# A change to a kernel

A Trainium2 kernel in raw Bass. Each change is traced through the code before it is run; then its result is given, and at the end why.

## The inputs

From the reference program:

~~~python
D_MODEL = 1024
BATCH = 1
SEQ = 512
DEPTH = 2
CHUNK = 64
EPS = 1e-6
N_EVEN = (DEPTH + 1) // 2
N_ODD = DEPTH // 2
A_WIDTH = 512
A_BLOCKS = 8
A_BLOCK = A_WIDTH // A_BLOCKS
CONV_WIDTH = 4
RG_C = 8.0
B_HEADS = 8
B_HEAD_DIM = 64
B_WIDTH = B_HEADS * B_HEAD_DIM
LEFT_CHUNKS = 8
BAND = LEFT_CHUNKS + 1
REL_CLIP = 256
AB_IN = 2 * A_WIDTH + 3 * B_WIDTH
AB_MIX = A_WIDTH + B_WIDTH
C_HEADS = 8
C_DK = 128
C_DV = 128
C_WIDTH = C_HEADS * C_DK
C_IN = 2 * C_HEADS * C_DK + 2 * C_HEADS * C_DV
N_GROUPS = 4
EXPERTS_PER_GROUP = 8
N_EXPERTS = N_GROUPS * EXPERTS_PER_GROUP
TOP_K = 2
D_EXPERT = 512
MOE_BLOCK = 128
kernel_name = "hybrid_rglru_chunkattn_hgrn2_hmoe"
_drawn_inputs = setup_inputs
def setup_inputs(seed: int = 0) -> dict:
    key = jax.random.key(seed)
    ks = jax.random.split(key, 24)
    def nrm(k, shape, scale):
        return jax.random.normal(k, shape, jnp.float32) * scale
    u = jax.random.uniform(ks[11], (N_EVEN, A_WIDTH), jnp.float32, minval=0.9, maxval=0.999)
    log_a = jnp.log(u) / RG_C
    rg_lambda = log_a - jnp.log(-jnp.expm1(log_a))
    return {
        "x": nrm(ks[0], (BATCH, SEQ, D_MODEL), 1.0),
        "norm_mix_g": 1.0 + nrm(ks[1], (DEPTH, D_MODEL), 0.02),
        "norm_ffn_g": 1.0 + nrm(ks[2], (DEPTH, D_MODEL), 0.02),
        "norm_final_g": 1.0 + nrm(ks[3], (D_MODEL,), 0.02),
        "ab_w_in": nrm(ks[4], (N_EVEN, D_MODEL, AB_IN), D_MODEL ** -0.5),
        "ab_conv_w": nrm(ks[5], (N_EVEN, CONV_WIDTH, A_WIDTH), CONV_WIDTH ** -0.5),
        "ab_conv_b": nrm(ks[6], (N_EVEN, A_WIDTH), 0.01),
        "rg_w_a": nrm(ks[7], (N_EVEN, A_BLOCKS, A_BLOCK, A_BLOCK), A_BLOCK ** -0.5),
        "rg_b_a": nrm(ks[8], (N_EVEN, A_WIDTH), 0.01),
        "rg_w_x": nrm(ks[9], (N_EVEN, A_BLOCKS, A_BLOCK, A_BLOCK), A_BLOCK ** -0.5),
        "rg_b_x": nrm(ks[10], (N_EVEN, A_WIDTH), 0.01),
        "rg_lambda": rg_lambda,
        "attn_rel_bias": nrm(ks[12], (N_EVEN, B_HEADS, 2 * REL_CLIP + 1), 0.1),
        "ab_w_out": nrm(ks[13], (N_EVEN, AB_MIX, D_MODEL), AB_MIX ** -0.5),
        "c_w_in": nrm(ks[14], (N_ODD, D_MODEL, C_IN), D_MODEL ** -0.5),
        "c_lb_logits": nrm(ks[15], (N_ODD + 1, C_WIDTH), 0.5),
        "c_norm_g": 1.0 + nrm(ks[16], (N_ODD, C_HEADS * C_DV), 0.02),
        "c_w_out": nrm(ks[17], (N_ODD, C_HEADS * C_DV, D_MODEL), (C_HEADS * C_DV) ** -0.5),
        "moe_router_group": nrm(ks[18], (DEPTH, D_MODEL, N_GROUPS), D_MODEL ** -0.5),
        "moe_router_expert": nrm(ks[19], (DEPTH, D_MODEL, N_EXPERTS), D_MODEL ** -0.5),
        "moe_w_gate": nrm(ks[20], (DEPTH, N_EXPERTS, D_MODEL, D_EXPERT), D_MODEL ** -0.5),
        "moe_w_up": nrm(ks[21], (DEPTH, N_EXPERTS, D_MODEL, D_EXPERT), D_MODEL ** -0.5),
        "moe_w_down": nrm(ks[22], (DEPTH, N_EXPERTS, D_EXPERT, D_MODEL), D_EXPERT ** -0.5),
    }
def setup_inputs(seed=0):
    import zlib
    import numpy as np
    out = dict(_drawn_inputs(seed))
    spreads = {}
    factors = {'norm_final_g': 8.991, 'rg_b_a': 22.563, 'rg_b_x': 5.039, 'c_norm_g': 3.296}
    for name, (base, spread) in spreads.items():
        noise = np.random.default_rng([zlib.crc32(name.encode()), seed]).standard_normal(out[name].shape)
        drawn = base * np.exp(spread * noise) if base else spread * noise
        out[name] = __import__('jax').numpy.asarray(drawn.astype(out[name].dtype))
    for name, factor in factors.items():
        out[name] = (out[name] * factor).astype(out[name].dtype)
    return out
~~~

## The kernel

This version passes the check below. Parts that the changes do not touch are left out, as marked.

~~~python
from contextlib import ExitStack
import numpy as np
import concourse.bass as bass
from concourse import mybir
ALU = mybir.AluOpType
ACT = mybir.ActivationFunctionType
AX = mybir.AxisListType
F32 = mybir.dt.float32
U32 = mybir.dt.uint32
I32 = mybir.dt.int32
P = 128
D = 1024
T = 512
NT = T // P
NC = D // P
EPS = 1e-6
HEADS_B = 8
AW = 512
CONV = 4
CLIP = 256
HEADS_C = 8
LEVELS = 7
NG, NPG = 4, 8
NE = NG * NPG
F = 512
FC = F // P
CAP = 56
ROW = 64
BURST = 4
BLOCKS = -(-T // CAP)
LATE = 4
PAIRS = LATE // 2
NS = NE - LATE
PICK = 4
# ... lines 35 to 40 stand in the diff
class Banks:
    def __init__(self, count):
        self.uses = [0] * count
        self.jobs = {}
    def add(self, job, bank):
        self.jobs[job] = (bank, self.uses[bank])
        self.uses[bank] += 1
class Steps:
    def __init__(self, eng, sem):
        self.eng, self.sem, self.base, self.n = eng, sem, 0, 0
    def then(self, ins):
        self.n += 1
        ins.then_inc(self.sem, 1)
        self.eng.wait_ge(self.sem, self.base + self.n)
def trunk(nc, x, cols, final_g, ab_w_in, rg_w_a, rg_w_x, bias_rev, ab_w_out, c_w_in, c_w_out, router,
          w_gate, w_up, w_down, out):
    with ExitStack() as ctx:
        def sb(name, shape, dt=F32):
            return ctx.enter_context(nc.sbuf_tensor("sb_" + name, shape, dt))
        def sem(name):
            return ctx.enter_context(nc.semaphore(name))
        h = sb("h", [P, NT, D])
        ident = sb("ident", [P, P])
        tri = sb("tri", [P, P])
        ones = sb("ones", [P, P])
        iota = sb("iota", [P, ROW])
        gkey = sb("gkey", [P, NG])
        ekey = sb("ekey", [P, NE])
        tokval = sb("tokval", [P, 2, NT])
        tables = sb("tables", [P, LEVELS * P + T])
        masks = tables[:, 0:LEVELS * P].rearrange("p (a b) -> p a b", a=LEVELS)
        keep = tables[:, LEVELS * P:]
        vec = sb("vec", [P, sum(n for _, n in COLS)])
        rt = sb("rt", [P, 2, NC, NG + NE])
        fg = sb("fg", [P, 2, NC])
        eps_t = sb("eps_t", [P, 1])
        warm = sb("warm", [P, 1])
        ss = sb("ss", [P, 5, NT])
        std = sb("std", [P, 5, NT])
        rstd = sb("rstd", [P, 5, NT])
        ring = sb("ring", [P, SLOTS, SLOT])
# ... lines 82 to 120 left out
        def slots(first, count):
            return ring[:, first:first + count, :].rearrange("p a b -> p (a b)")
# ... lines 123 to 128 left out
        xh = ring[:, 8, :].rearrange("p (t d) -> p t d", t=NT)
        xs = ring[:, 5, :].rearrange("p (t d) -> p t d", t=NT)
# ... lines 131 to 145 left out
                         ("pen", (NG,))])
        me = carve(low, [("xgT", (2, NC, PICK * CAP))])
        me.update(carve(high, [("sel", (NT, PICK * ROW)), ("rows", (2, D)), ("hT", (FC * CAP,)), ("silu", (F,)),
                               ("hrow", (F,)), ("tab", (3, NE)), ("B", (2, NT, NE))]))
        me.update(carve(low[:, 2 * NC * PICK * CAP:], [("A", (2, NT, CAP))]))
        me.update(carve(high[:, NT * PICK * ROW + D:], [("spread", (NT, NE))]))
        fin_g = tables[:, 0:D]
        fin_c = ring[:, 0, D:2 * D]
        hg = ring[:, 3, :].rearrange("p (t d) -> p t d", t=NT)
        more_slots = EXPERT_SLOTS[(NS + 1) % 3]
        xh2 = ring[:, 6, :].rearrange("p (t d) -> p t d", t=NT)
        junk2 = me["sel"].rearrange("p a b -> p (a b)")
        late_sel = me["rows"][:, 0, :].rearrange("p (i t s) -> p i t s", i=PAIRS, t=NT)
        late_pick = low[:, 0:PAIRS * T].rearrange("p (i t) -> p i t", i=PAIRS)
        hT_odd = low[:, PAIRS * T:PAIRS * T + FC * CAP]
        diag = low[:, PAIRS * T + FC * CAP:PAIRS * T + FC * CAP + 2 * P].rearrange("p (k t) -> p k t", k=2)
        def late_rows(e):
            return me["rows"][ROW * (e % 2):ROW * (e % 2) + ROW, 1 - (e - NS) // 2, :]
        def inner(e):
            return hT_odd if e >= NS and e % 2 else me["hT"]
        zeros = high[:, 1024:1024 + D]
        def yrow(t):
            return ring[:, (2, 8)[t // 2], (t % 2) * 2 * D:(t % 2 + 1) * 2 * D].rearrange("p (k d) -> p k d", k=2)
        filled = [sem(f"filled{b}") for b in range(8)]
        drained = [sem(f"drained{b}") for b in range(8)]
        ring_in = [sem(f"ring_in{s}") for s in range(SLOTS)]
        x_in = [sem(f"x_in{t}") for t in range(NT)]
        vec_in, diag_in, router_in, final_in = (sem(n) for n in ("vec_in", "diag_in", "router_in", "final_in"))
        rtab_in, rtab_full, rtab_out, strip_ready = (sem(n) for n in ("rtab_in", "rtab_full", "rtab_out",
                                                                      "strip_ready"))
        strip_in = [sem(f"strip_in{j}") for j in range(4)]
        made, dve_made, diag_zero, eps_made = (sem(n) for n in ("made", "dve_made", "diag_zero", "eps_made"))
        dve_step, pool_step = sem("dve_step"), sem("pool_step")
        lam_in, lam_exp, cl_ready, lb_in, lb_exp = (sem(n) for n in ("lam_in", "lam_exp", "cl_ready", "lb_in",
                                                                     "lb_exp"))
        ss_ready, std_ready, rstd_ready, xh_ready, h_ready = (sem(n) for n in ("ss_ready", "std_ready", "rstd_ready",
                                                                               "xh_ready", "h_ready"))
        out_ready, out_stored = [sem(f"out_ready{t}") for t in range(NT)], sem("out_stored")
        h_made = sem("h_made")
        zero_made, zero_out = sem("zero_made"), sem("zero_out")
        gu_half = sem("gu_half")
        late_ready, fin_ready, hg_ready = sem("late_ready"), sem("fin_ready"), [sem(f"hg_ready{t}") for t in range(NT)]
        xc_ready, rg_x, rg_a, rg_t, rg_m2, rg_m, gelu_in, gelu_t, ya_ready = (
            sem(n) for n in ("xc_ready", "rg_x", "rg_a", "rg_t", "rg_m2", "rg_m", "gelu_in", "gelu_t", "ya_ready"))
        prob_exp, prob_ready = sem("prob_exp"), sem("prob_ready")
        (f_ready, kk_ready, lf_ready, b_ready, sgg_ready, e_sub, e_exp, qk_ready, eb_ready, dl_sub, dl_exp, qe_ready,
         kh_ready, osq_ready, rs_ready, y_ready) = (
            sem(n) for n in ("f_ready", "kk_ready", "lf_ready", "b_ready", "sgg_ready", "e_sub", "e_exp", "qk_ready",
                             "eb_ready", "dl_sub", "dl_exp", "qe_ready", "kh_ready", "osq_ready", "rs_ready",
                             "y_ready"))
        (route_in, route_exp, one_hot, sel_ready, slots_hot, table_ready, flag_ready, router_scaled) = (
            sem(n) for n in ("route_in", "route_exp", "one_hot", "sel_ready", "slots_hot", "table_ready",
                             "flag_ready", "router_scaled"))
        ov_done = sem("more_done")
        moving = sem("moving")
        turning = sem("turning")
        silu_ready, half_out = sem("silu_ready"), sem("half_out")
        scattered = [sem(f"scattered{j}") for j in range(2)]
        yrow_in = [sem(f"yrow_in{t}") for t in range(NT)]
        rsum_ready, act_step = sem("rsum_ready"), sem("act_step")
        ov = [{k: sem(f"more{l}_{k}") for k in ("w", "pe", "dve", "act", "idx", "sel", "scatter", "tab", "tabpe",
                                                "step")} for l in range(2)]
        bk = Banks(8)
        NA = HEADS_B // 2 * NT
        FIRST = (6, 0)
        def moe_bank(l, k):
            return (FIRST[l] + k) % 8
        def plan_norm(n):
            for t in range(NT):
                for half in range(2):
                    bk.add(("xt", n, t, half), (2 * t + half) % 8)
        def plan_moe(l):
            for nb in range(2):
                for t in range(NT):
                    bk.add(("out", l, t, nb), moe_bank(l, 4 * nb + t))
            for t in range(NT):
                for half in range(2):
                    bk.add(("xt", 2 * l + 1, t, half),
                           moe_bank(l, 2 * (t % 2) + half if t < NT - 1 else 6 - half))
                bk.add(("lg", l, t), moe_bank(l, 4 + t % 2))
                bk.add(("pos", l, t), moe_bank(l, 4 + t % 2))
            bk.add(("tab", l), moe_bank(l, 6))
# ... lines 228 to 230 left out
            for e in range(NE):
                bk.add(("gu", l, e), moe_bank(l, 3 if e >= NS and e % 2 else 7))
                bk.add(("ht", l, e), moe_bank(l, 4))
                bk.add(("dn", l, e), moe_bank(l, {NS + 1: 2, NS + 3: 7}.get(e, 5)))
# ... lines 235 to 258 left out
        plan_norm(2)
        for H in range(HEADS_C + 2):
            for k in range(4):
                if H < HEADS_C:
                    bk.add(("c", H, k), k)
                if k == 0 and H >= 2:
                    bk.add(("o", H - 2), 7)
                if k == 1 and H >= 2:
                    bk.add(("osum", H - 2), 6)
                if 1 <= H <= HEADS_C:
                    for L in (2 * k, 2 * k + 1):
                        bk.add(("lev", H - 1, L), 4 + L % 2)
                    if k == 1:
                        bk.add(("khT", H - 1), 6)
                    if k == 2:
                        bk.add(("dst", H - 1), 6)
        plan_moe(1)
        def wait_full(eng, job):
            b, n = bk.jobs[job]
            eng.wait_ge(filled[b], n + 1)
        def wait_drained(eng, job):
            b, n = bk.jobs[job]
            eng.wait_ge(drained[b], n + 1)
        def drains(ins, job):
            ins.then_inc(drained[bk.jobs[job][0]], 1)
        def bank(job):
            return ps[bk.jobs[job][0]]
        loads = [0] * SLOTS
        w0_in, w1_in, e_in = [], [], []
        def place(lst, s):
            loads[s] += 1
            lst.append((s, loads[s]))
        for i in range(7):
            place(w0_in, i % 3)
        for l in range(2):
            if l == 1:
                for i in range(HEADS_C + 2):
                    place(w1_in, (0, 2, 1)[i % 3])
# ... lines 297 to 303 stand in the diff
            return w.rearrange("a (p c) n -> (a p) (c n)", p=P)
        def wblock(s, n):
            return ring[:, s, :].rearrange("p (c n) -> p c n", c=n)
        block = ctx.enter_context(nc.Block())
        @block.sync
        def _(sp):
            for t in range(NT):
                sp.dma_start(xs[:, t, :], x[0, t * P:(t + 1) * P, :]).then_inc(x_in[t], 16)
            def w0_load(i):
                s, _ = w0_in[i]
                src = ab_w_in[0][:, i * 512:(i + 1) * 512] if i < 5 else \
                    ab_w_out[0][:, (i - 5) * 512:(i - 4) * 512]
                sp.dma_start(wblock(s, NC), src.rearrange("(c p) n -> p c n", p=P)).then_inc(ring_in[s], 16)
            w0_load(0)
            w0_load(1)
            sp.wait_ge(diag_zero, 2)
            for dst, src in ((m0["wa"], rg_w_a), (m0["wx"], rg_w_x)):
                for par in range(2):
                    sp.dma_start(dst[64 * par:64 * par + 64, :, 64 * par:64 * par + 64],
                                 src[0, par::2].rearrange("n c d -> c n d")).then_inc(diag_in, 16)
            w0_load(2)
            sp.dma_start(m0["rtab"][0:HEADS_B, 255:639], bias_rev[:, 0:384]).then_inc(rtab_in, 16)
            sp.wait_ge(rtab_full, 2)
            sp.dma_start(bias_d, m0["rtab"][0:HEADS_B, :]).then_inc(rtab_out, 16)
            sp.wait_ge(rtab_out, 16)
            def strip(hd):
                if hd >= 4:
                    wait_drained(sp, ("S", NT * (hd // 2 - 2) + NT - 1, hd % 2))
                sp.dma_start(m0["strip"][:, hd % 4, :],
                             bass.AP(tensor=bias_d.tensor, offset=hd * 640, ap=[[1, P], [1, T]])
                             ).then_inc(strip_in[hd % 4], 16)
            for hd in range(4):
                strip(hd)
            sp.wait_ge(zero_made, 1)
            for l in range(2):
                sp.dma_start(y_d[l].rearrange("(a p) d -> p a d", p=P),
                             zeros.unsqueeze(1).broadcast_to([P, 2 * NT, D])).then_inc(zero_out, 16)
            row = 2 * NC * (NG + NE)
            width, ffn_at = cols.shape[1], 2 * NC
            for a in range(NC):
                part = slice(16 * a, 16 * a + 16)
                for l in range(2):
                    sp.dma_start(rt[part, l, :, :], bass.AP(
                        tensor=router.tensor, offset=(l * NC + a) * (NG + NE),
                        ap=[[NC * row, 16], [row, NC], [1, NG + NE]])).then_inc(router_in, 16)
                    sp.dma_start(fg[part, l, :], bass.AP(
                        tensor=cols.tensor, offset=ffn_at + l * NC + a,
                        ap=[[NC * width, 16], [width, NC]]), allow_slow_non_contiguous=True).then_inc(router_in, 16)
            last_of = [("xa", 3), ("ga", 3), ("q", 3), ("k", 3), ("v", 3)]
            for i in range(3, 7):
                wait_full(sp, last_of[i - 3])
                w0_load(i)
            for hd in range(4, HEADS_B):
                strip(hd)
# ... lines 358 to 363 stand in the diff
                    wait_full(sp, ("O", NA - 1))
                    for e, part in ((0, 0), (0, 1), (0, 2), (1, 0), (1, 1), (1, 2), (2, 2)):
                        weight_load(l, e, part)
                    for part in range(2):
                        wait_full(sp, ("out", l, NT - 1, part))
                        weight_load(l, 2, part)
                else:
                    wait_full(sp, ("c", HEADS_C - 1, 3))
                    weight_load(l, 2, 0)
                    sp.wait_ge(y_ready, HEADS_C)
                    weight_load(l, 1, 0)
                    weight_load(l, 1, 1)
                    sp.dma_start(fin_g, final_g[None, :].broadcast_to([P, D])).then_inc(final_in, 16)
                    wait_full(sp, ("out", l, NT - 1, 0))
                    weight_load(l, 1, 2)
                    wait_full(sp, ("out", l, NT - 1, 1))
                    weight_load(l, 2, 1)
                    weight_load(l, 2, 2)
                for half in range(2):
                    if half == 0:
# ... lines 384 to 393 stand in the diff
                    wait_full(sp, ("gu", l, e - 3))
                    weight_load(l, e, 0)
# ... lines 396 to 409 stand in the diff
                o = ov[l]
                with sp.If(more > 0):
                    with sp.Fori(0, NE) as e:
                        srcs = [by_partition(w[l, bass.ds(e, 1)]) for w in (w_gate, w_up, w_down)]
                        sp.wait_ge(o["pe"], e * (4 * (BLOCKS - 1)) + 1)
                        for s, src in zip(more_slots, srcs):
                            sp.dma_start(ring[:, s, :], src).then_inc(o["w"], 16)
                    sp.wait_ge(o["pe"], NE * 4 * (BLOCKS - 1) + 1)
            def rows_back(l):
                sp.wait_ge(ov_done, l + 1)
                back = y_d[l].rearrange("(k t p) d -> t p k d", k=2, t=NT)
                for t in range(NT):
                    wait_full(sp, ("gu" if t < 2 else "dn", l, NS + 1))
                    sp.dma_start(yrow(t), back[t]).then_inc(yrow_in[t], 16)
            moe_loads(0)
            more_loads(0)
            rows_back(0)
            for i, (s, _) in enumerate(w1_in):
                if i == 1:
                    sp.wait_ge(h_ready, 4)
                if i == 2:
                    wait_full(sp, ("dn", 0, NE - 1))
                if i >= 3:
                    wait_full(sp, ("c", i - 3, 3))
                if i < HEADS_C:
                    sp.dma_start(ring[:, s, :], c_w_in[i]).then_inc(ring_in[s], 16)
                else:
                    nb = i - HEADS_C
                    sp.dma_start(wblock(s, NC), c_w_out[0][:, nb * 512:(nb + 1) * 512]
                                 .rearrange("(c p) n -> p c n", p=P)).then_inc(ring_in[s], 16)
                if i == 3:
                    sp.wait_ge(h_ready, 2 * (NT - 1))
                    wait_drained(sp, ("add", 0, NT - 1, 1))
                    for part in range(3):
                        weight_load(1, 0, part)
            moe_loads(1)
            more_loads(1)
            rows_back(1)
# ... lines 448 to 452 left out
        def _(pe):
# ... lines 454 to 460 left out
            def turn_rows(n, tiles=range(NT)):
                for t in tiles:
                    pe.wait_ge(xh_ready, n // 2 * NT + t + 1)
                    src = xh if n == 0 else xh2
                    for half in range(2):
                        job = ("xt", n, t, half)
                        dst = opens(job)
                        for c in range(4):
                            mm = nc.tensor.transpose(dst[:, c * P:(c + 1) * P],
                                                     src[:, t, (half * 4 + c) * P:(half * 4 + c + 1) * P], ident[:])
                        fills(mm, job)
            def xT_ready(n, tiles=range(NT)):
                for t in tiles:
                    for half in range(2):
                        wait_drained(pe, ("xt", n, t, half))
            def out_part(l, block, y, t, nb, c):
                s, k = block
                job = ("out", l, t, nb)
                if c == 0:
                    pe.wait_ge(ring_in[s], 16 * k)
                    opens(job)
                mm = nc.tensor.matmul(bank(job)[:], y[:, c, t * P:(t + 1) * P], wblock(s, NC)[:, c, :],
                                      start=(c == 0), stop=(c == NC - 1))
                if c == NC - 1:
                    fills(mm, job)
            def out_proj(l, blocks, y, begun):
                n = 2 * l + 1
                for t in range(NT):
                    for c in range(begun[0][t], NC):
                        out_part(l, blocks[0], y, t, 0, c)
                for t in range(NT):
                    for c in range(begun[1][t], NC):
                        out_part(l, blocks[1], y, t, 1, c)
                        if t > 0 and c == 1:
                            turn_raw(l, t - 1)
                        if t > 0 and c == 3:
                            logits(l, t - 1)
                    if t > 0:
                        positions(l, t - 1)
                pick_first(l, 0, range(0, 4))
                turn_raw(l, NT - 1)
# ... lines 502 to 509 stand in the diff
                n = 2 * l + 1
                for nb in range(2):
                    wait_drained(pe, ("out", l, t, nb))
                for half in range(2):
                    job = ("xt", n, t, half)
                    dst = opens(job)
                    for c in range(4):
                        mm = nc.tensor.transpose(dst[:, c * P:(c + 1) * P], h_cols(t, half * 4 + c), ident[:])
                    fills(mm, job)
            def logits(l, t):
                if t == 0:
                    pe.wait_ge(router_scaled, 2)
                for half in range(2):
                    wait_drained(pe, ("xt", 2 * l + 1, t, half))
                dst = opens(("lg", l, t))
                for c in range(NC):
                    mm = nc.tensor.matmul(dst[:, 0:NG + NE], hx["hT"][:, c, :], rt[:, l, c, :],
                                          start=(c == 0), stop=(c == NC - 1))
                fills(mm, ("lg", l, t))
            def positions(l, t):
                pe.wait_ge(one_hot, l * NT + t + 1)
                dst = opens(("pos", l, t))
                mm = nc.tensor.matmul(dst[:, 0:NE], tri[:], hx["M"][:, t, :], start=True, stop=(t == 0))
                if t > 0:
                    mm = nc.tensor.matmul(dst[:, 0:NE], ones[:], hx["S"][:, t - 1, :], start=False, stop=True)
                fills(mm, ("pos", l, t))
            def pick_first(l, t, cs=range(NC)):
                pe.wait_ge(sel_ready, (l * (NE // PICK + 3)) + t + 1)
                for c in cs:
                    if t == 0 and c % 2 == 0:
                        opens(("pick", l, 0, c // 2))
                    dst = bank(("pick", l, 0, c // 2))
                    mm = nc.tensor.matmul(dst[:, (c % 2) * PICK * CAP:(c % 2 + 1) * PICK * CAP], h_cols(t, c),
                                          hx["sel"][:, t, :], start=(t == 0 and c % 2 == 0),
                                          stop=(t == NT - 1 and c % 2 == 1))
                    if t == NT - 1 and c % 2 == 1:
                        fills(mm, ("pick", l, 0, c // 2))
# ... lines 547 to 557 left out
            def proj0(i, name):
                s, k = w0_in[i]
                pe.wait_ge(ring_in[s], 16 * k)
# ... lines 561 to 571 left out
            def scores(n):
                pair, i = n // NT, n % NT
# ... lines 574 to 577 left out
                N = (i + 1) * P
                cuts = [0, N] if N < 3 * P else [0, N // 2, N]
                for a, b in zip(cuts, cuts[1:]):
                    for z in range(2):
                        part = slice(64 * z, 64 * z + 64)
                        if a == 0:
                            opens(("S", n, z))
                        mm = nc.tensor.matmul(bank(("S", n, z))[:, a:b], m0["q"][part, pair, i * P:(i + 1) * P],
                                              m0["k"][part, pair, a:b], start=True, stop=True)
# ... lines 587 to 597 left out
            def values(n):
                pair, i = n // NT, n % NT
# ... lines 600 to 605 left out
                for kt in range(i + 1):
                    for z in range(2):
                        hd = 2 * pair + z
# ... lines 609 to 650 left out
            def gate_up(l, slots, j, q, cs=range(NC), k=7):
                dst = ps[moe_bank(l, k)]
                for c in cs:
# ... lines 654 to 657 left out
            def turn_hidden(l):
                for c in range(FC):
# ... lines 660 to 662 left out
            def down(l, slots, cs=range(FC), k=5, src=me["hT"]):
                dst = ps[moe_bank(l, k)]
                for c in cs:
                    for z in range(2):
                        mm = nc.tensor.matmul(dst[64 * z:64 * z + CAP, :], src[:, c * CAP:(c + 1) * CAP],
                                              wblock(slots[2], FC)[:, c, z * 512:(z + 1) * 512],
                                              start=(c == 0), stop=(c == FC - 1))
                return mm
            def slot_table(l):
                pe.wait_ge(slots_hot, l + 1)
                dst = opens(("tab", l))
                nc.tensor.matmul(dst[:, 256:256 + NE], ones[:], hx["S"][:, NT - 1, :], start=True, stop=True)
                for i in range(2 * NT):
                    mm = nc.tensor.matmul(dst[0:CAP, 0:NE], me["A"][:, i // NT, i % NT, :],
                                          me["B"][:, i // NT, i % NT, :], start=(i == 0), stop=(i == 2 * NT - 1))
                fills(mm, ("tab", l))
            def expert(l, e):
                g, q = e // PICK, e % PICK
                three = EXPERT_SLOTS[e % 3]
                for s, k in e_in[l * NE + e][0:2]:
                    pe.wait_ge(ring_in[s], 16 * k)
                opens(("gu", l, e))
                if e == 0:
                    for b in range(4):
                        wait_drained(pe, ("pick", l, 0, b))
                        mm = gate_up(l, three, 0, 0, (2 * b, 2 * b + 1))
                        if b == 1:
                            mm.then_inc(gu_half, 1)
                else:
                    if q == 0:
                        for b in range(4):
                            wait_drained(pe, ("pick", l, g, b))
                    mm = gate_up(l, three, g % 2, q)
                fills(mm, ("gu", l, e))
                if e == 1:
                    slot_table(l)
                pick(l, g + 1, q, range(0, 5))
                wait_drained(pe, ("gu", l, e))
                opens(("ht", l, e))
                pe.sem_inc(turning, 1)
                fills(turn_hidden(l), ("ht", l, e))
                pick(l, g + 1, q, range(5, 8))
                s, k = e_in[l * NE + e][2]
                pe.wait_ge(ring_in[s], 16 * k)
                wait_drained(pe, ("ht", l, e))
# ... lines 708 to 716 stand in the diff
                    fills(mm, ("gu", l, e))
            def last_turn(l, e):
                wait_drained(pe, ("gu", l, e))
                opens(("ht", l, e))
# ... lines 721 to 729 stand in the diff
                if cs[-1] == FC - 1:
                    fills(mm, ("dn", l, e))
            def last_experts(l):
                a, b, c, d = range(NS, NE)
                for n in range(4):
                    wait_drained(pe, ("pick", l, NS // PICK, n))
                last_gate_up(l, a, range(0, 8))
                last_gate_up(l, b, range(0, 4))
                last_turn(l, a)
                last_gate_up(l, b, range(4, 8))
                last_down(l, a, range(0, 3))
                last_turn(l, b)
                last_down(l, a, range(3, 4))
                last_down(l, b, range(0, 4))
                more_blocks(l)
# ... lines 745 to 757 stand in the diff
                for i in range(PAIRS):
                    dst = opens(("gt", l, i))
                    for t in range(NT):
                        mm = nc.tensor.transpose(dst[:, t * P:(t + 1) * P], late_sel[:, i, t, :], ident[:])
                    fills(mm, ("gt", l, i))
            def late_add(l, i, t):
                for e in (NS + 2 * i, NS + 2 * i + 1):
                    wait_drained(pe, ("dn", l, e))
                wait_drained(pe, ("gt", l, i))
                for nb in range(2):
                    job = ("add", l, t, nb)
                    if i == 0:
                        opens(job)
                    mm = nc.tensor.matmul(bank(job)[:], late_pick[:, i, t * P:(t + 1) * P],
                                          me["rows"][:, 1 - i, nb * 512:(nb + 1) * 512], start=(i == 0),
                                          stop=(i == PAIRS - 1 and t < NT - 1))
                    if i == PAIRS - 1 and t < NT - 1:
                        fills(mm, job)
            def add_rows(l, t):
                pe.wait_ge(late_ready, 2 * l + 2)
                pe.wait_ge(yrow_in[t], 16 * (l + 1))
                for nb in range(2):
                    for k in range(2):
                        mm = nc.tensor.matmul(bank(("add", l, t, nb))[:], diag[:, k, :],
                                              yrow(t)[:, k, nb * 512:(nb + 1) * 512], start=False, stop=(k == 1))
                    fills(mm, ("add", l, t, nb))
            def more_blocks(l):
                pe.wait_ge(flag_ready, l + 1)
                more = pe.value_load(flag[0:1, l:l + 1], min_val=0, max_val=1)
                o, per_e = ov[l], BLOCKS - 1
                with pe.If(more > 0):
                    wait_drained(pe, ("dn", l, NS + 1))
                    pe.sem_inc(o["pe"], 1)
                    with pe.Fori(0, per_e) as b:
                        pe.wait_ge(o["tab"], b * 2 + 1)
                        for i in range(2 * NT):
                            mm = nc.tensor.matmul(ps[moe_bank(l, 6)][0:CAP, 0:NE], me["A"][:, i // NT, i % NT, :],
                                                  me["B"][:, i // NT, i % NT, :], start=(i == 0), stop=(i == 2 * NT - 1))
# ... lines 796 to 814 left out
            def moe(l):
                pick_first(l, 3)
                for e in range(NS):
# ... lines 818 to 825 left out
            def proj1(H, k):
                s, n = w1_in[H]
                if k == 0:
                    pe.wait_ge(ring_in[s], 16 * n)
                w = ring[:, s, :].rearrange("p (c k n) -> p c k n", c=NC, k=4)
# ... lines 831 to 914 left out
        def _(act):
# ... lines 916 to 938 left out
            def take_turned(n, t):
                for half in range(2):
                    job = ("xt", n, t, half)
                    wait_full(act, job)
                    for c in range(4):
                        k = half * 4 + c
# ... lines 945 to 1011 left out
            for n in range(NA + 1):
                if n < NA:
                    N = (n % NT + 1) * P
# ... lines 1015 to 1019 left out
                if n >= 1:
                    q = n - 1
                    N = (q % NT + 1) * P
# ... lines 1023 to 1027 left out
            def silu(l, e):
                wait_full(act, ("gu", l, e))
                if e > 0:
                    wait_drained(act, ("gu", l, e - 1))
                A(me["silu"][64:64 + CAP, :], bank(("gu", l, e))[0:CAP, :], ACT.Silu).then_inc(silu_ready, 1)
            def act_expert(l, e):
                silu(l, e)
                wait_full(act, ("dn", l, e))
                if e >= 2:
                    act.wait_ge(scattered[e % 2], 16 * (l * (NS // 2) + e // 2))
                A(half_row(me["rows"][0:CAP, e % 2, :], 0), chunked(ps[moe_bank(l, 5)][0:CAP, :]), ACT.Copy
                  ).then_inc(half_out, 1)
            def keep_rows(l, e, nb):
                wait_full(act, ("dn", l, e))
                return A(half_row(late_rows(e), nb), chunked(bank(("dn", l, e))[64 * nb:64 * nb + ROW, :]), ACT.Copy)
            def last_experts(l):
                a, b, c, d = range(NS, NE)
                silu(l, a)
                silu(l, b)
                act.wait_ge(scattered[1], 16 * (l + 1) * (NS // 2))
# ... lines 1048 to 1059 left out
                drains(keep_rows(l, d, 1), ("dn", l, d))
# ... lines 1061 to 1071 left out
            def moe(l):
                mixer_end(l)
                for e in range(NS):
# ... lines 1075 to 1147 left out
        def _(pool):
# ... lines 1149 to 1194 left out
            def moe(l):
                pool.wait_ge(table_ready, l + 1)
                pool.wait_ge(zero_out, 32)
                for e in range(NS):
                    wait_drained(pool, ("dn", l, e))
                    scatter_rows(l, e % 2, ri[:, e:e + 1]).then_inc(scattered[e % 2], 16)
                for j in range(2):
                    pool.wait_ge(scattered[j], 16 * (l + 1) * (NS // 2))
# ... lines 1203 to 1269 left out
            wait_full(pool, ("gu", 1, NS + 1))
            g.tensor_copy(fin_c.rearrange("p (c q) -> p c q", c=NC), chunked(fin_g)).then_inc(fin_ready, 1)
        @block.vector
        def _(dve):
# ... lines 1274 to 1284 left out
            def turned_rows(n, t):
                gain = at["mix_g"]
                for half in range(2):
                    job = ("xt", n, t, half)
                    c0 = (n // 2) * NC + half * 4
                    wait_full(dve, job)
                    drains(v.tensor_tensor(xT[:, half * 4:half * 4 + 4, t * P:(t + 1) * P],
# ... lines 1292 to 1447 left out
            for n in range(NA + 3):
                if n < NA:
                    pair, N = n // NT, (n % NT + 1) * P
                    for z in range(2):
                        strip = 2 * (pair % 2) + z
                        if n % NT == 0:
                            dve.wait_ge(strip_in[strip], 16 * (pair // 2 + 1))
                            v.memset(m0["strip"][64:128, strip, T - 64:T], -1e30).then_inc(strip_ready, 1)
                            dve.wait_ge(strip_ready, 2 * pair + z + 1)
# ... lines 1457 to 1462 left out
                if 1 <= n <= NA:
                    q = n - 1
                    N = (q % NT + 1) * P
# ... lines 1466 to 1471 left out
                if n >= 3:
                    q = n - 3
                    pair, i = q // NT, q % NT
                    wait_full(dve, ("O", q))
                    drains(v.tensor_copy(m0["y"][:, 4 + pair, i * P:(i + 1) * P][:, ::-1], bank(("O", q))[:, 0:P]),
# ... lines 1477 to 1480 left out
            def take_pick(l, g, b):
                job = ("pick", l, g, b)
                wait_full(dve, job)
                if g >= 2 and b == 0:
                    wait_full(dve, ("gu", l, (g - 1) * PICK - 1))
# ... lines 1486 to 1525 left out
            def hidden_rows(l, k=7):
                return v.tensor_tensor(me["hrow"][0:CAP, :].rearrange("p (c q) -> p c q", c=FC),
                                       chunked(me["silu"][64:64 + CAP, :], FC), chunked(ps[moe_bank(l, k)][64:64 + CAP, :], FC),
                                       ALU.mult)
            def dve_expert(l, e):
# ... lines 1531 to 1534 left out
                drains(hidden_rows(l), ("gu", l, e))
                wait_full(dve, ("ht", l, e))
                if e > 0:
                    wait_full(dve, ("dn", l, e - 1))
                drains(v.tensor_copy(me["hT"], ps[moe_bank(l, 4)][:, 0:FC * CAP]), ("ht", l, e))
# ... lines 1540 to 1550 left out
                if e >= 2:
                    dve.wait_ge(scattered[e % 2], 16 * (l * (NS // 2) + e // 2))
                drains(v.tensor_copy(half_row(me["rows"][0:CAP, e % 2, :], 1), chunked(ps[moe_bank(l, 5)][64:64 + CAP, :])),
                       ("dn", l, e))
                if q == PICK - 1 and g + 2 < NE // PICK:
                    selections(l, g + 2)
            def last_hidden(l, e):
                dve.wait_ge(silu_ready, l * NE + e + 1)
                wait_full(dve, ("ht", l, e - 1))
                drains(hidden_rows(l, 3 if e % 2 else 7), ("gu", l, e))
            def last_turned(l, e):
                wait_full(dve, ("ht", l, e))
                wait_full(dve, ("dn", l, e - 2 if e >= NS + 2 else NS - 1))
                drains(v.tensor_copy(inner(e), ps[moe_bank(l, 4)][:, 0:FC * CAP]), ("ht", l, e))
            def keep_rows(l, e):
                dve.wait_ge(half_out, l * NE + e + 1)
                drains(v.tensor_copy(half_row(late_rows(e), 1), chunked(bank(("dn", l, e))[64:64 + ROW, :])), ("dn", l, e))
            def last_experts(l):
                a, b, c, d = range(NS, NE)
                last_hidden(l, a)
                last_turned(l, a)
                dve.wait_ge(scattered[0], 16 * (l + 1) * (NS // 2))
# ... lines 1573 to 1575 left out
                dve.wait_ge(scattered[1], 16 * (l + 1) * (NS // 2))
# ... lines 1577 to 1587 left out
            def late_gates(l):
                for i in range(LATE):
                    for k, dst in ((0, late[:, i, :]), (1, late[:, LATE, :])):
                        st.then(v.scalar_tensor_tensor(out=dst.unsqueeze(2), in0=me["B"][:, k, :, NS + i:NS + i + 1],
# ... lines 1592 to 1594 left out
            def late_selections(l):
                for i in range(LATE):
                    for t in range(NT):
                        ins = v.tensor_scalar(late_sel[:, i // 2, t, ROW * (i % 2):ROW * (i % 2) + ROW], iota[:],
                                              slot_key[:, t, NS + i:NS + i + 1], late[:, i, t:t + 1],
                                              ALU.is_equal, ALU.mult)
                return ins
            def more_blocks(l):
# ... lines 1603 to 1606 left out
                with dve.If(more > 0):
                    dve.wait_ge(o["pe"], 1)
                    for j in range(2):
                        dve.wait_ge(scattered[j], 16 * (l + 1) * (NS // 2))
# ... lines 1611 to 1627 left out
                    with dve.Fori(0, NE) as e:
                        for b in range(per_e):
# ... lines 1630 to 1646 left out
                            v.tensor_copy(me["hT"], ps[moe_bank(l, 4)][:, 0:FC * CAP]).then_inc(o["dve"], 1)
# ... lines 1648 to 1677 left out
            def moe(l):
# ... lines 1679 to 1681 left out
                for e in range(NS):
# ... lines 1683 to 1799 left out
def kernel(**inputs):
# ... lines 1801 to 1815 left out
    feeds = {
# ... lines 1817 to 1819 left out
        "w_gate": a["moe_w_gate"], "w_up": a["moe_w_up"], "w_down": a["moe_w_down"],
# ... lines 1821 to 1832 left out
~~~

## The check

Each version is built for the chip and then run in the instruction-level simulator with its race detector on. The run must end, and the outputs must be finite and agree with the reference within bounds. A version can fail by a data race, a semaphore race, a deadlock, NaN or inf, wrong values, a read of memory that it has not written, or a refusal by the build. The simulator fills memory that was never written with NaN and refuses most reads of bytes that still belong to an earlier tile.

## Change 1, to the kernel above

~~~diff
--- before.py
+++ after.py
@@ -35,6 +35,7 @@
 OFF = float(1 << 20)
 SLOTS, SLOT = 9, 8 * 512
 EXPERT_SLOTS = ((3, 4, 5), (6, 7, 1), (2, 0, 8))
+HALVES = ((3, 0), (3, 1), (NE - 2, 0), (NE - 2, 1), (NE - 1, 0), (NE - 1, 1), (NE - 1, 2))
 GELU_A, GELU_B = 0.044715, 0.7978845608028654
 COLS = [("mix_g", 2 * NC), ("ffn_g", 2 * NC), ("conv_w", 4 * CONV), ("conv_b", 4), ("b_a", 4), ("b_x", 4),
         ("lam", 4), ("lb0", 8), ("lb1", 8), ("norm_g", 8)]
@@ -297,7 +298,7 @@
             for e in range(NE):
                 e_in.append([])
                 for part, s in enumerate(EXPERT_SLOTS[e % 3]):
-                    if e == 3 and part < 2:
+                    if (e, part) in HALVES:
                         loads[s] += 1
                     place(e_in[-1], s)
         def by_partition(w):
@@ -358,6 +359,10 @@
             def weight_load(l, e, part):
                 w, (s, _) = (w_gate, w_up, w_down)[part], e_in[l * NE + e][part]
                 sp.dma_start(ring[:, s, :], by_partition(w[l, e:e + 1])).then_inc(ring_in[s], 16)
+            def half_load(l, e, part, half):
+                w, (s, _), n = (w_gate, w_up, w_down)[part], e_in[l * NE + e][part], SLOT // 2
+                sp.dma_start(ring[:, s, half * n:(half + 1) * n],
+                             by_partition(w[l, e:e + 1])[:, half * n:(half + 1) * n]).then_inc(ring_in[s], 16)
             def moe_loads(l):
                 if l == 0:
                     sp.wait_ge(ya_ready, 1)
@@ -384,10 +389,8 @@
                         sp.wait_ge(gu_half, l + 1)
                     else:
                         wait_full(sp, ("gu", l, 0))
-                    for part, w in enumerate((w_gate, w_up)):
-                        s, n = EXPERT_SLOTS[0][part], SLOT // 2
-                        sp.dma_start(ring[:, s, half * n:(half + 1) * n],
-                                     by_partition(w[l, 3:4])[:, half * n:(half + 1) * n]).then_inc(ring_in[s], 16)
+                    half_load(l, 3, 0, half)
+                    half_load(l, 3, 1, half)
                 wait_full(sp, ("dn", l, 0))
                 weight_load(l, 3, 2)
                 for e in range(4, NS):
@@ -396,14 +399,23 @@
                     weight_load(l, e, 1)
                     wait_full(sp, ("dn", l, e - 3))
                     weight_load(l, e, 2)
-                for pair in range(NS, NE, 2):
-                    for e in (pair, pair + 1):
-                        wait_full(sp, ("gu", l, e - 3))
-                        weight_load(l, e, 0)
-                        weight_load(l, e, 1)
-                    for e in (pair, pair + 1):
-                        wait_full(sp, ("dn", l, e - 3))
-                        weight_load(l, e, 2)
+                for e in (NS, NS + 1):
+                    wait_full(sp, ("gu", l, e - 3))
+                    weight_load(l, e, 0)
+                    weight_load(l, e, 1)
+                for e in (NS, NS + 1):
+                    wait_full(sp, ("dn", l, e - 3))
+                    weight_load(l, e, 2)
+                for e in (NS + 2, NS + 3):
+                    wait_full(sp, ("gu", l, e - 3))
+                    for half in range(2):
+                        half_load(l, e, 0, half)
+                        half_load(l, e, 1, half)
+                wait_full(sp, ("dn", l, NS - 1))
+                weight_load(l, NS + 2, 2)
+                wait_full(sp, ("dn", l, NS))
+                half_load(l, NS + 3, 2, 0)
+                half_load(l, NS + 3, 2, 1)
             def more_loads(l):
                 sp.wait_ge(flag_ready, l + 1)
                 more = sp.value_load(flag[0:1, l:l + 1], min_val=0, max_val=1)
@@ -502,8 +514,8 @@
                 pick_first(l, 0, range(4, 8))
                 logits(l, NT - 1)
                 pick_first(l, 1)
+                positions(l, NT - 1)
                 pick_first(l, 2)
-                positions(l, NT - 1)
             def h_cols(t, c):
                 return h[:, t, c * P:(c + 1) * P]
             def turn_raw(l, t):
@@ -708,9 +720,9 @@
                 opens(("dn", l, e))
                 fills(down(l, three), ("dn", l, e))
             def last_gate_up(l, e, cs):
+                for s, k in e_in[l * NE + e][0:2]:
+                    pe.wait_ge(ring_in[s], 16 * (k - 1 if (e, 0) in HALVES and cs[-1] < NC // 2 else k))
                 if cs[0] == 0:
-                    for s, k in e_in[l * NE + e][0:2]:
-                        pe.wait_ge(ring_in[s], 16 * k)
                     opens(("gu", l, e))
                 mm = gate_up(l, EXPERT_SLOTS[e % 3], (e // PICK) % 2, e % PICK, cs, 3 if e % 2 else 7)
                 if cs[-1] == NC - 1:
@@ -721,9 +733,9 @@
                 pe.sem_inc(turning, 1)
                 fills(turn_hidden(l), ("ht", l, e))
             def last_down(l, e, cs):
+                s, k = e_in[l * NE + e][2]
+                pe.wait_ge(ring_in[s], 16 * (k - 1 if (e, 2) in HALVES and cs[-1] < FC // 2 else k))
                 if cs[0] == 0:
-                    s, k = e_in[l * NE + e][2]
-                    pe.wait_ge(ring_in[s], 16 * k)
                     wait_drained(pe, ("ht", l, e))
                     opens(("dn", l, e))
                 mm = down(l, EXPERT_SLOTS[e % 3], cs, {NS + 1: 2, NS + 3: 7}.get(e, 5), inner(e))
@@ -745,13 +757,16 @@
                 late_turn(l)
                 late_add(l, 0, 0)
                 late_add(l, 0, 1)
-                last_gate_up(l, c, range(0, 8))
+                last_gate_up(l, c, range(0, 4))
+                last_gate_up(l, c, range(4, 8))
+                last_gate_up(l, d, range(0, 4))
                 last_turn(l, c)
-                last_gate_up(l, d, range(0, 8))
+                last_gate_up(l, d, range(4, 8))
                 last_down(l, c, range(0, 3))
                 last_turn(l, d)
                 last_down(l, c, range(3, 4))
-                last_down(l, d, range(0, 4))
+                last_down(l, d, range(0, 2))
+                last_down(l, d, range(2, 4))
                 late_add(l, 0, 2)
             def late_turn(l):
                 pe.wait_ge(late_ready, 2 * l + 1)
~~~

### Trace

1. The hunks in order:
 - `HALVES` names (3,0), (3,1), (30,0), (30,1), (31,0), (31,1), (31,2), since NE = 32.
 - `place`: each pair in `HALVES` adds one extra count to `loads[s]`.
 - `half_load`: a DMA on SP into half of a ring slot, +16 on `ring_in[s]`.
 - `moe_loads`, e = 3: the same four DMAs through the helper.
 - `moe_loads`, experts 30 and 31: gate, up and (31 only) down arrive in halves.
 - `out_proj`: `positions(l, NT - 1)` moves ahead of `pick_first(l, 2)`.
 - `last_gate_up` and `last_down`: a wait at every call, for `k - 1` on a first half.
 - `last_experts` on PE: c and d are cut at half, and d's first half goes ahead of `last_turn(l, c)`.

2. Counts. `EXPERT_SLOTS[30 % 3]` is (3, 4, 5) and `EXPERT_SLOTS[31 % 3]` is (6, 7, 1).
 - Slot 3, l = 0: experts 0, 3, ..., 27 are ten experts, with one extra load for expert 3, so 11 loads. Expert 30 then adds two, so k = 13.
 - The DMAs agree: 11 loads give 176, half 0 brings 192, half 1 brings 208. `16 * (k - 1)` is 192 and `16 * k` is 208.
 - `(30, 2)` is outside `HALVES` and is loaded whole by `weight_load(l, NS + 2, 2)`. `(31, 2)` is inside and gets two `half_load`s.
 - For l = 1 the counts carry on, and w1 loads use `place` too. The totals agree.

3. Does the half of a slot match the half that PE reads? `by_partition` makes `(c n)` along a partition. For gate and up, c runs over 8 with n = 512, so elements 0 to 2047 are c = 0..3; `cs[-1] < NC // 2` means c = 0..3. For down, `wblock(slots[2], FC)` has c = 4 with n = 1024, so the first half is c = 0, 1; `cs[-1] < FC // 2` holds for `range(0, 2)`. The halves match. `last_down(l, c, range(0, 3))` concerns (30, 2), whole, with wait k.

4. Are the slots free when overwritten? Slots 3 and 4 for expert 30 were last read by gate and up of expert 27, and `wait_full(sp, ("gu", l, e - 3))` precedes the loads. Slots 6 and 7 for expert 31 were read by expert 28, and `("gu", l, 28)` is waited for. Slot 1 held 28's down weights, and `wait_full(sp, ("dn", l, NS))` precedes the two halves. Slot 5 waits on `("dn", l, 27)`. No overwrite hazard here.

5. Can PE reach a wait that SP cannot serve? SP waits for gu 27, gu 28, dn 27 and dn 28. On PE, gu 27 and dn 27 end before `last_experts`; gu 28 and dn 28 end in its first half, before c. No cycle.

6. `positions(l, NT - 1)` earlier: it waits `one_hot` for tile 3, which follows `logits(l, NT - 1)`, already issued before `pick_first(l, 1)`. Its bank is `moe_bank(l, 5)`, shared with `("lg", l, 3)`, whose use number precedes it. Its operand `hx["S"][:, 2, :]` comes from earlier tiles. Could the DVE hold tile 3's one-hot until `pick_first(l, 2)` ran? `pick_first` for t = 2 signals nothing: `fills` is only for t = NT - 1. So no engine waits on an increment of its own, and tile 3's one-hot, which follows `logits(l, NT - 1)`, needs nothing that PE issues behind it: the move closes.

7. d's first half ahead of `last_turn(l, c)`: d uses `moe_bank(l, 3)`, c uses `moe_bank(l, 7)`. `opens(("gu", l, 31))` needs bank 3's preceding user drained; some plan lines (235 to 258) and the late `add` banks are left out. The a/b sequence has the same shape: b's half is issued ahead of `last_turn(l, a)`. That does not prove bank 3 free of a late `add` job, so this point stays open on the unseen lines. Splitting a group in two calls changes no accumulation here: `gate_up` is given the same c values in the same order.

8. Now the half waits. SP issues, for e = 30, with nothing between them:
 `half_load(l, e, 0, 0)`, `half_load(l, e, 1, 0)`, `half_load(l, e, 0, 1)`, `half_load(l, e, 1, 1)`.
 On slot 3 the first and the third both do `.then_inc(ring_in[s], 16)` on `ring_in[3]`. No wait in SP orders the third after the first's completion. PE then executes, for `last_gate_up(l, c, range(0, 4))`, `pe.wait_ge(ring_in[3], 192)` from 176. Which increments can bring 192?
 - Half 0's sixteen, as intended.
 - Half 1's sixteen, or any mixture, since both DMAs are in flight together.

9. Does issue order on one queue rescue it? The Trainium skill's DMA page says a DMA raises its semaphore by one per participating engine, that the engines finish independently, and that completion is not FIFO per issuing engine. It names this exact arithmetic: with two DMAs in flight on one semaphore, a wait for the first's total can pass before the first has landed, because the second's early completions fill the count. It calls for one semaphore per in-flight slot. So 192 does not show half 0 present; PE may read c = 0..3 of slot 3 too early.

10. Was the same pattern already in the passing kernel? Expert 3 also had two DMAs on one `ring_in`. There the readers in `expert` wait only `16 * k`, the sum of both, so every increment must have arrived whichever comes first. The intermediate value was never waited on. Other waits on counts of DMAs use either one semaphore per tile (`x_in[t]`, `yrow_in[t]`, `strip_in[j]`) or the total (`zero_out` at 32). The intermediate wait is new with this change.

11. The remaining instances. Slot 4 (`ring_in[4]`) for expert 30, slots 6 and 7 for expert 31, and slot 1 for `last_down(l, d, range(0, 2))`: `half_load(l, NS + 3, 2, 0)` and `half_load(l, NS + 3, 2, 1)` are back to back on `ring_in[1]`. All five have a `k - 1` wait with two unordered increments able to meet it, in both layers. The later waits for `k` are sound, since they need both.

12. Weighing. Counts, layout, slot reuse and the moved `positions` hold. Bank 3's order is unseen. The fault on every schedule is the wait at `16 * (k - 1)`, which increments from either half can meet; the early read of weights follows from it, so it ranks as a semaphore race before a data race. In a run where half 0 happened to finish first the values would be right, so wrong values are less likely as the first sign. The forecast is that the race detector rejects the wait on `ring_in[3]` (or `ring_in[4]`) in the first layer's expert 30.

Verdict before the run: it fails with a semaphore race (chance of passing: 8 in 100).

### Result

The version failed with a semaphore race.

~~~text
SemaphoreRace: PE (I-3025) waits for semaphore $119 ring_in3 >= 192, which can be met by SP (I-275) (incremented it to 192) and also by SP (I-277) (incremented it to 208): on hardware the wait may pass after either.
~~~

## Trying a fix

Steps 8 to 11 found it. PE (I-3025) wants `ring_in3 >= 192` from 176; SP's I-275 (to 192) and I-277 (to 208) are slot 3's two `half_load` DMAs for expert 30. Each `k - 1` wait needs a semaphore the other half cannot raise, for slots 4, 6, 7 and 1 too.

~~~diff
--- before.py
+++ after.py
@@ -36,5 +36,5 @@
 SLOTS, SLOT = 9, 8 * 512
 EXPERT_SLOTS = ((3, 4, 5), (6, 7, 1), (2, 0, 8))
-HALVES = ((3, 0), (3, 1), (NE - 2, 0), (NE - 2, 1), (NE - 1, 0), (NE - 1, 1), (NE - 1, 2))
+HALVES = ((3, 0), (3, 1))
 GELU_A, GELU_B = 0.044715, 0.7978845608028654
 COLS = [("mix_g", 2 * NC), ("ffn_g", 2 * NC), ("conv_w", 4 * CONV), ("conv_b", 4), ("b_a", 4), ("b_x", 4),
@@ -171,4 +171,5 @@
         drained = [sem(f"drained{b}") for b in range(8)]
         ring_in = [sem(f"ring_in{s}") for s in range(SLOTS)]
+        tail_in = {(e, part): sem(f"tail_in{e}_{part}") for e, part in ((NE - 2, 0), (NE - 1, 0), (NE - 1, 1))}
         x_in = [sem(f"x_in{t}") for t in range(NT)]
         vec_in, diag_in, router_in, final_in = (sem(n) for n in ("vec_in", "diag_in", "router_in", "final_in"))
@@ -363,5 +364,6 @@
                 w, (s, _), n = (w_gate, w_up, w_down)[part], e_in[l * NE + e][part], SLOT // 2
                 sp.dma_start(ring[:, s, half * n:(half + 1) * n],
-                             by_partition(w[l, e:e + 1])[:, half * n:(half + 1) * n]).then_inc(ring_in[s], 16)
+                             by_partition(w[l, e:e + 1])[:, half * n:(half + 1) * n]
+                             ).then_inc(tail_in[e, part // 2] if half == 1 and e >= NS else ring_in[s], 16)
             def moe_loads(l):
                 if l == 0:
@@ -722,5 +724,7 @@
             def last_gate_up(l, e, cs):
                 for s, k in e_in[l * NE + e][0:2]:
-                    pe.wait_ge(ring_in[s], 16 * (k - 1 if (e, 0) in HALVES and cs[-1] < NC // 2 else k))
+                    pe.wait_ge(ring_in[s], 16 * k)
+                if (e, 0) in tail_in and cs[-1] >= NC // 2:
+                    pe.wait_ge(tail_in[e, 0], 32 * (l + 1))
                 if cs[0] == 0:
                     opens(("gu", l, e))
@@ -735,5 +739,7 @@
             def last_down(l, e, cs):
                 s, k = e_in[l * NE + e][2]
-                pe.wait_ge(ring_in[s], 16 * (k - 1 if (e, 2) in HALVES and cs[-1] < FC // 2 else k))
+                pe.wait_ge(ring_in[s], 16 * k)
+                if (e, 1) in tail_in and cs[-1] >= FC // 2:
+                    pe.wait_ge(tail_in[e, 1], 16 * (l + 1))
                 if cs[0] == 0:
                     wait_drained(pe, ("ht", l, e))
~~~

Each late first half alone now raises `ring_in[s]` to `16 * k`. Second halves of gate and up share one semaphore per expert, waited on only at the full 32 per layer; the down half has its own at 16 per layer. Layer 1's increments follow layer 0's waits. Slot 3's count falls to 12, matching `place`. The risks are three more semaphores and bank 3's order, which rests partly on left-out plan lines; both look smaller than the fault closed. Chance of passing: 86 in 100.

The patched version passed the check.

The run confirms that no race is left with the second halves on `tail_in`, and that bank 3's order, partly on left-out lines, holds in the simulator; the patched version was not run on a chip. The patch cures the fault. Gate and up of one expert share a semaphore, so the second-half wait needs both, which PE reads together anyway. It gives up no overlap, and both cuts and the moved `positions` stay.

## Why change 1 failed

A count that two DMAs in flight can both raise identifies a landed DMA only at the total. The rule is the one that step 9 takes from the Trainium skill's DMA page. Before the change these lines were safe because experts 30 and 31 were loaded whole by `weight_load`, each load was waited for before its slot was filled again, and expert 3's halves were read only at their total.

A chip would be exposed too: PE could multiply by stale weights.

The trace in hindsight. Steps 8 and 9 decided it, and the DMA page's rule on shared semaphores is the right one. Step 11's "All five have a `k - 1` wait" is right with slot 3 counted. Step 10 correctly names what protected expert 3: its reader waits for `16 * k`. Its list of the other waits on DMA counts is wrong: `scattered[e % 2]`, and `ring_in[s]` for the whole loads, are also waited on at counts that later DMAs pass. Those waits are safe because each later DMA is ordered after the wait or after the DMAs that it counts. Step 7 rested on left-out lines about bank 3; the patched version leaves that order untouched and passes, so the simulator finds no fault there. Step 6's move of `positions` also stands in the patched version.

To carry over. When one load is split into two DMAs and a consumer starts after the first, check that the first half can be told by a semaphore that the second does not raise, or that the second is issued only after the first's full count or after the consumer's wait; with both in flight, an intermediate value of a shared count does not say which half landed.
